# A change to a kernel

A Trainium2 kernel in raw Bass for eight cores. Each change is traced through the code before it is run; then its result is given, and at the end why.

## The inputs

From the reference program:

~~~python
D_MODEL = 1024
BATCH = 4
SEQ = 4096
DEPTH = 1
DN_HEADS = 4
DN_HEAD_K = 128
DN_HEAD_V = 128
DN_CONV = 4
DN_CHUNK = 64
DF_HEADS = 4
DF_HEAD = 64
DF_BLOCK = 128
ROPE_THETA = 500000.0
ROPE_DIM = DF_HEAD // 4
FFN_DIM = 2816
FFN_CONV = 3
EPS = 1e-6
POS_OFFSET_MAX = 1024
DN_QK = DN_HEADS * DN_HEAD_K
DN_V = DN_HEADS * DN_HEAD_V
DF_QK = 2 * DF_HEADS * DF_HEAD
DF_V = DF_HEADS * 2 * DF_HEAD
MIX_WIDTH = DN_V + DF_V
IN_SIZES = (DN_QK, DN_QK, DN_V, DN_V, DN_HEADS, DN_HEADS, DF_QK, DF_QK, DF_V)
IN_WIDTH = sum(IN_SIZES)
IN_SPLITS = tuple(sum(IN_SIZES[:i + 1]) for i in range(len(IN_SIZES) - 1))
def setup_inputs(seed: int = 0) -> dict:
    key = jax.random.key(seed)
    ks = jax.random.split(key, 24)
    f32 = jnp.float32
    L = DEPTH
    def nrm(k, shape, scale):
        return jax.random.normal(k, shape, f32) * scale
    def gain(k, n):
        return 1.0 + 0.02 * jax.random.normal(k, (L, n), f32)
    x = jax.random.normal(ks[0], (BATCH, SEQ, D_MODEL), f32)
    offset = jax.random.randint(ks[1], (BATCH, 1), 0, POS_OFFSET_MAX, dtype=jnp.int32)
    positions = offset + jnp.arange(SEQ, dtype=jnp.int32)[None, :]
    dt = jnp.exp(jax.random.uniform(ks[2], (L, DN_HEADS), f32, math.log(1e-3), math.log(1e-1)))
    dn_dt_bias = dt + jnp.log(-jnp.expm1(-dt))
    dn_a_log = jnp.log(jax.random.uniform(ks[3], (L, DN_HEADS), f32, 1.0, 16.0))
    return {
        'x': x,
        'positions': positions,
        'norm1_w': gain(ks[4], D_MODEL),
        'w_in': nrm(ks[5], (L, D_MODEL, IN_WIDTH), D_MODEL ** -0.5),
        'dn_conv_w': nrm(ks[6], (L, DN_CONV, 2 * DN_QK + DN_V), DN_CONV ** -0.5),
        'dn_a_log': dn_a_log,
        'dn_dt_bias': dn_dt_bias,
        'dn_norm_w': gain(ks[7], DN_HEAD_V),
        'df_q_norm_w': gain(ks[8], DF_HEAD),
        'df_k_norm_w': gain(ks[9], DF_HEAD),
        'df_lambda_q1': nrm(ks[10], (L, DF_HEAD), 0.1),
        'df_lambda_k1': nrm(ks[11], (L, DF_HEAD), 0.1),
        'df_lambda_q2': nrm(ks[12], (L, DF_HEAD), 0.1),
        'df_lambda_k2': nrm(ks[13], (L, DF_HEAD), 0.1),
        'df_subln_w': gain(ks[14], 2 * DF_HEAD),
        'w_out': nrm(ks[15], (L, MIX_WIDTH, D_MODEL), MIX_WIDTH ** -0.5),
        'norm2_w': gain(ks[16], D_MODEL),
        'w_up': nrm(ks[17], (L, D_MODEL, 2 * FFN_DIM), D_MODEL ** -0.5),
        'ffn_conv_w': nrm(ks[18], (L, FFN_CONV, 2 * FFN_DIM), FFN_CONV ** -0.5),
        'ffn_conv_b': nrm(ks[19], (L, 2 * FFN_DIM), 0.02),
        'w_down': nrm(ks[20], (L, FFN_DIM, D_MODEL), FFN_DIM ** -0.5),
    }
~~~

## The kernel

This version passes the check below. Parts that the changes do not touch are left out, as marked.

~~~python
import contextlib
import math
import numpy as np
import ml_dtypes
import concourse.bass as bass
import concourse.mybir as mybir
from concourse.bass_utils import run_bass_kernel_spmd
F32 = mybir.dt.float32
BF16 = mybir.dt.bfloat16
I32 = mybir.dt.int32
F32R = mybir.dt.float32r
ALU = mybir.AluOpType
# ... lines 13 to 17 left out
NOB = 17
# ... lines 19 to 24 left out
    def __init__(self, sem, events, step=1):
        self.sem = sem
        self.at = {}
# ... lines 28 to 34 left out
    def step(self, key, engine, ns, rank, after=(), banks=(), table=None, late=100):
        self.steps[key] = (engine, ns, rank, after, banks, table, late)
    def run(self):
        self.order, self.engine, self.bank, self.freed, self.end = {}, {}, {}, {}, {}
        steps = self.steps
        left, follow = {}, {}
        for key, (engine, ns, rank, after, banks, table, late) in steps.items():
# ... lines 42 to 101 left out
def build_program():
# ... lines 103 to 118 left out
    P, A, V, G, SP = nc.tensor, nc.scalar, nc.vector, nc.gpsimd, nc.sync
    es = contextlib.ExitStack()
    def sem(name):
        return es.enter_context(nc.semaphore(name))
    def tally(name, events, step=1):
        return Tally(sem(name), events, step)
    def sb(stack, name, shape, dt, side=None):
        return stack.enter_context(nc.sbuf_tensor(name, shape, dt, side=side))
    def bufs(stack, name, n, shape, dt):
        return [sb(stack, "%s_%d" % (name, i), shape, dt) for i in range(n)]
    def banks(stack, name, n, dt=F32):
        shape = [128, 512] if dt == F32 else [128, 1024]
        return [stack.enter_context(nc.psum_tensor("%s_%d" % (name, i), shape, dt)) for i in range(n)]
# ... lines 132 to 139 left out
    mixA = sb(rs_, "mixA", [128, NOB * 512], BF16, side="right")
# ... lines 141 to 147 left out
    identb = cb[:, 0:128]
# ... lines 149 to 157 left out
    ph = contextlib.ExitStack()
# ... lines 159 to 204 left out
    mixB = sb(rs_, "mixB", [128, NOB * 512], BF16, side="right")
    at = contextlib.ExitStack()
# ... lines 207 to 210 left out
    ph = contextlib.ExitStack()
# ... lines 212 to 220 left out
    sqd = bufs(ph, "sqd", 2, [128, 512], BF16)
    rsd = bufs(ph, "rsd", 2, [128, 512], F32)
    qn = bufs(ph, "qn", 2, [128, 512], BF16)
    u1 = bufs(ph, "u1", 2, [128, 512], F32)
    u2 = bufs(ph, "u2", 2, [128, 512], F32)
    df_ps = banks(ph, "dfps", 3)
    dn_nrm = banks(ph, "dfnrm", 2)
    df_rot = banks(ph, "dfrot", 2)
    df_v = banks(ph, "dfv", 1)
    ph.close()
    ph = contextlib.ExitStack()
    Wo = sb(rs_, "Wo", [128, 8 * 1024], BF16, side="right")
    NPT = 5
    PT = bufs(ph, "PT", NPT, [128, 1024], BF16)
    raw = sb(ph, "raw", [128, 1024], F32)
    hPT = sb(ph, "hPT", [128, 256], BF16)
    PaccP = bufs(ph, "PaP", 2, [128, 1024], BF16)
    PaccO = bufs(ph, "PaO", 2, [128, 1024], BF16)
    rec = sb(ph, "rec", [128, 1024], F32)
    rms = sb(ph, "rms", [128, 512], F32)
    osqd = sb(ph, "osqd", [128, 512], BF16)
    pO = wide_banks(ph, "pO", 1)[0]
    SLOT = wide_banks(ph, "slot", 3)
    ph.close()
    at.close()
# ... lines 246 to 252 stand in the diff
    Wd = sb(fh, "Wd", [128, 11 * 1024], BF16)
    ph = contextlib.ExitStack()
    w2r = sb(ph, "w2r", [128, D], F32)
    xr = bufs(ph, "xr", 3, [128, D], F32)
    hr = hts
    hsq = sb(ph, "hsq", [128, D], BF16)
# ... lines 259 to 265 stand in the diff
    wup1 = sb(ph, "wup1", [128, 11 * 2048], BF16)
    uacc = [bufs(ph, "uacc%d" % a, 2, [128, 384], F32) for a in range(3)]
    sgt = bufs(ph, "sg", 2, [128, 384], F32)
    actT = [bufs(ph, "act%d" % a, 11, [128, 384], BF16) for a in range(2)]
    up_ps = banks(ph, "upps", 6)
    dn_ps2 = banks(ph, "downps", 2)
    ph.close()
    fh.close()
    def wup(pas, i, w, k):
        if pas == 0:
            t, j, n = (wbuf, i, 9) if i < 9 else (wup0b, i - 9, 2)
        else:
            t, j, n = wup1, i, 11
        o = ((k * 2 + w) * n + j) * 128
        return t[:, o:o + 128]
    const_in = sem("const_in")
    setup = tally("setup", ["expA", "negA", "l1", "s1", "l2", "s2", "expl", "lam", "onesr", "subln"])
    pool_setup = sem("pool_setup")
    phase = sem("phase")
    KC, QC, VC, ZC = (4, 5, 6, 7), (0, 1, 2, 3), (8, 9, 10, 11), (12, 13, 14, 15)
    TTS = range(8)
    def own_tile(tt):
        return tt >= 3
    def own(c):
        return c >= OB0
    def tile_chains(tt):
# ... lines 292 to 307 left out
    for b in range(NB):
        tt = b // 4
        at = b - 6.5
        step(("xl", b), "sp", 100, at, [("xn", b - 3)], late=4500 if b >= 4 else 9000)
        step(("sq", b), "act", 1060, at, [("xl", b), ("xT", b - 2), ("xn", b - 4)])
        step(("xln", b), "act", 210, at, [("sq", b)], table="exp")
# ... lines 314 to 318 left out
    for tt in TTS:
        at = 4 * tt - 4.8
# ... lines 321 to 331 left out
        for i, cc in enumerate(chains):
            at = 4 * tt - 4.7 + 3.0 * i / len(chains)
            N = 512 - first_col(tt, cc)
            f = wide[N]
# ... lines 336 to 346 left out
            if N == 512:
# ... lines 348 to 350 left out
            step(("t0", tt, cc), "dve", 490 * f, at + 0.1, [("st", tt, cc), ("hi", tt, cc)] + acc_free)
# ... lines 352 to 358 left out
            else:
# ... lines 360 to 362 left out
                step(("nm", tt, cc), "pe", 300 * f, at + 0.2, [("q2", tt, cc)] + ([("mu",) + qks[m - 3]] if m >= 3 else []), banks=[("proj", [("ln", tt, cc)])])
                step(("ln", tt, cc), "act", 600 * f, at + 0.2, [("nm", tt, cc)] + ([("mu",) + qks[m - 3]] if m >= 3 else []), table="exp")
                step(("rx", tt, cc), "act", 630 * f, at + 0.2, [("ln", tt, cc)], table="exp")
# ... lines 366 to 369 left out
        at = 4 * tt - 2.9
# ... lines 371 to 378 left out
        at = c - 2.6
# ... lines 380 to 415 left out
        at = c - 0.3
# ... lines 417 to 433 left out
    on = {e: tally("dn_" + e, plan.order[e]) for e in ("pe", "act", "dve", "pool")}
# ... lines 435 to 456 left out
        per = 2 if own_tile(tt) else 1
# ... lines 458 to 483 left out
    rp_dve = tally("rp_dve", [e for tt in TTS for e in [("pc", tt), ("rm", tt)] + [(s, tt, t) for t in range(2) for s in ("a", "ni", "nf", "sb")]])
    rp_act = tally("rp_act", [("sin", tt, t) for tt in TTS for t in range(2)])
    ev = []
    df_walk(lambda n: ev.append(("proj", n)), lambda n: ev.append(("pn", n)), lambda b: ev.append(("v", b)), lambda n: ev.append(("pq", n)), lambda tt: None)
    df_pe = tally("df_pe", ev)
    ev = []
    df_walk(lambda n: ev.append(("sqd", n)), lambda n: ev.extend([("ln", n), ("rs", n)]), lambda b: ev.append(("v", b)), lambda n: None, lambda tt: None)
    df_act = tally("df_act", ev)
    df_dve = tally("df_dve", [e for n in range(NDF + 1) for e in ([("qn", n)] if n < NDF else []) + ([(s, n - 1) for s in ("u1", "u2", "add")] if n > 0 else [])])
# ... lines 493 to 522 left out
    at_pe = tally("at_pe", ev)
    uses = [e for e in ev if e[0] not in ("O", "hO")]
    use_n = {e: n for n, e in enumerate(uses)}
    at_act = tally("at_act", [a for e in uses for a in {"hS": [("hP",)], "S": [("P",) + e[1:]], "den": [("dl",) + e[1:], ("dr",) + e[1:]], "ms": [("ml",) + e[1:], ("mr",) + e[1:]]}[e[0]]])
# ... lines 527 to 536 left out
            if t - 2 in ms_step:
                mix(ms_step[t - 2])
    ev = []
    dve_at_walk(lambda: ev.append(("hm",)), lambda p: ev.extend(([("m", p)] if pairs[p][1] >= groups[pairs[p][0]][2] else []) + [("acc", p)]),
                lambda g: ev.append(("raw", g)), lambda g: ev.extend([("o", g), ("oc", g)]), lambda g: ev.append(("mix", g)))
    at_dve = tally("at_dve", ev)
    at_pool = tally("at_pool", [("sq", g) for g in range(NG)])
    def slot(e):
        return SLOT[use_n[e] % 3]
    def slot_free(e):
        n = use_n[e] - 3
        return at_act.at[({"hS": "hP", "S": "P", "den": "dl", "ms": "ml"}[uses[n][0]],) + uses[n][1:]] if n >= 0 else 0
    def both(t):
        return t[:, :].rearrange("p (m t) -> p m t", m=2)
    def of_group(t, g):
        return t[:, 0:16] if g == 0 else t[:, 0:1024]
    def of_map(t, g, m):
        if g == 0:
            return t[:, 0:16].rearrange("p (h m t) -> p h m t", m=2, t=2)[:, :, m, :]
        return t[:, m * 512:(m + 1) * 512].rearrange("p (b t) -> p b t", t=128)
    def of_one(t, g):
        return t[:, 0:8].rearrange("p (h t) -> p h t", t=2) if g == 0 else t[:, 0:512].rearrange("p (b t) -> p b t", t=128)
    OBS = range(NOB)
    def rows(ob):
        return slice(0, 2) if ob == 0 else slice(0, 128)
    wo_in = sem("wo_in")
# ... lines 563 to 574 stand in the diff
    wup0b_in = sem("wup0b_in")
    wd_in = sem("wd_in")
    h_in = [sem("h_in%d" % j) for j in range(3)]
    h_out = [sem("h_out%d" % j) for j in range(3)]
    DEFER = 3
    def ff_walk(up, down):
        for pas in range(2):
            for tt in range(NFT):
                for i in range(11):
                    up(pas, tt, i)
                    if i == DEFER and (tt > 0 or pas > 0):
                        down(*((pas, tt - 1) if tt > 0 else (pas - 1, NFT - 1)))
        down(1, NFT - 1)
    def ff_blocks(tt):
        return [(FT[tt][0] // 128 + j, j) for j in range(FT[tt][1] // 128)]
    def down_of(pas, tt):
        return [(pas, ob) for ob, j in ff_blocks(tt)]
    ff_pairs = [(pas, tt, i) for pas in range(2) for tt in range(NFT) for i in range(11)]
    ff_n = {e: n for n, e in enumerate(ff_pairs)}
    ff_downs = [(pas, ob) for pas in range(2) for ob in range(16)]
    ff_dn = {e: n for n, e in enumerate(ff_downs)}
    ev = []
    ff_walk(lambda pas, tt, i: ev.extend(("up", pas, tt, i, w) for w in range(2)),
            lambda pas, tt: ev.extend(("dn", pas, ob, h) for ob, j in ff_blocks(tt) for h in range(2)))
    f_pe = tally("f_pe", ev)
    f_act = tally("f_act", [e for n, p in enumerate(ff_pairs + [None]) for e in
# ... lines 601 to 610 left out
    f_dve = tally("f_dve", ev + [("res",) + e + (h,) for e in down_of(1, NFT - 1) for h in range(2)])
# ... lines 612 to 625 left out
    def pe_xT(b):
# ... lines 627 to 629 left out
        for k in range(8):
            ins = P.transpose(out=pT[:, k * 128:(k + 1) * 128], in_=xn[b % 2][:, k * 128:(k + 1) * 128], identity=identb)
        signal(ins, "xT", b)
    def pe_gb(tt):
        ps = proj_bank("gb", tt)
# ... lines 635 to 643 left out
        ps = proj_bank("pj", tt, cc)
# ... lines 645 to 656 left out
    def pe_vT(tt, cc):
# ... lines 658 to 660 left out
        for j in range(4):
            ins = P.transpose(out=pT[:, hs(j)], in_=silb[v_n[tt, cc] % 2][:, hs(j)], identity=identb)
# ... lines 663 to 673 left out
        ps = core_bank("cs", tt)
# ... lines 675 to 687 left out
    def pe_fr(c):
# ... lines 689 to 693 left out
        for h in range(4):
            ins = P.transpose(out=pT[:, hs(h)], in_=kblk[:, hs(h)], identity=identb)
        signal(ins, "fr", c)
    def pe_ro(c):
        ps = core_bank("ro", c)
        pe_bank_free("ro", c)
        P.wait_ge(*done("g", c // 4))
        P.matmul(ps[:, :], lhsT=identb, rhs=negL, start=True, stop=False)
# ... lines 702 to 705 left out
        ps, kblk = core_bank("kk", c), chunk(kTt, c)
# ... lines 707 to 712 left out
    def pe_mT(c):
        ps = core_bank("mT", c)
        pe_bank_free("mT", c)
        P.wait_ge(*done("L0", c))
        for h in range(4):
            ins = P.transpose(out=ps[:, hs(h)], in_=Lt[c % 3][:, hs(h)].bitcast(F32), identity=identf)
        signal(ins, "mT", c)
    def pe_q(c, r):
# ... lines 721 to 725 left out
        elif r == 1:
# ... lines 727 to 729 left out
        elif r <= 5:
# ... lines 731 to 746 left out
    def pe_r2(c):
        ps = core_bank("r2", c)
        pe_bank_free("r2", c)
        P.wait_ge(*done("g", c // 4))
        P.matmul(ps[:, :], lhsT=identb, rhs=negT, start=True, stop=False)
# ... lines 752 to 755 left out
        ps = core_bank("eb", c)
# ... lines 757 to 762 left out
        ps, kblk, qblk = core_bank("qk", c), chunk(kTt, c), chunk(qTt, c)
# ... lines 764 to 770 left out
        ps, kblk = core_bank("W", c), chunk(kTt, c)
# ... lines 772 to 782 left out
        ps = core_bank("V", c)
# ... lines 784 to 790 left out
        ps = core_bank("S", c)
# ... lines 792 to 798 left out
        ps = core_bank("O", c)
# ... lines 800 to 850 left out
        ps = slot(("hS",))
# ... lines 852 to 860 left out
        ps = slot(("S", p))
        if use_n["S", p] >= 3:
            P.wait_ge(at_act.sem, slot_free(("S", p)))
# ... lines 864 to 880 left out
            P.wait_ge(at_act.sem, at_act.at["P", p])
# ... lines 882 to 885 left out
        ins.then_inc(at_pe.sem, 1)
    def pe_den(g):
        ps = slot(("den", g))
        P.wait_ge(at_act.sem, slot_free(("den", g)))
        if g == 0:
            P.wait_ge(at_dve.sem, at_dve.at[("hm",)])
            for kb in range(16):
                ins = P.matmul(ps[:, 0:16], lhsT=pval[:, :], rhs=hPT[:, kb * 16:(kb + 1) * 16], start=(kb == 0), stop=(kb == 15))
        else:
            P.wait_ge(at_dve.sem, at_dve.at["acc", g_last[g]])
            for m in range(2):
                hf = slice(m * 512, (m + 1) * 512)
                P.matmul(ps[:, hf], lhsT=pval[:, :], rhs=PaccP[g % 2][:, hf], start=True, stop=False)
                ins = P.matmul(ps[:, hf], lhsT=onesb, rhs=PaccO[g % 2][:, hf], start=False, stop=True)
        ins.then_inc(at_pe.sem, 1)
    def pe_ms(g):
        n = 8 if g == 0 else 512
        P.wait_ge(at_act.sem, slot_free(("ms", g)))
        P.wait_ge(at_pool.sem, at_pool.at["sq", g])
        P.matmul(slot(("ms", g))[:, 0:n], lhsT=ones128, rhs=osqd[:, 0:n], start=True, stop=True).then_inc(at_pe.sem, 1)
    def pe_wo(ob):
        for half in range(2):
            n = 2 * ob + half
            if n >= 6:
                P.wait_ge(o_dve.sem, o_dve.at["res", (n - 6) // 2, n % 2])
            for m in range(8):
# ... lines 912 to 923 stand in the diff
        n = ff_n[pas, tt, i]
        if (tt, i) == (0, 0):
            P.wait_ge(wup_in[pas], 16 * 16)
        if (pas, tt, i) == (0, 0, 9):
            P.wait_ge(wup0b_in, 16 * 16)
        if n >= 3:
            for w in range(2):
                P.wait_ge(f_dve.sem, f_dve.at[("c",) + ff_pairs[n - 3] + (0, w)])
# ... lines 932 to 938 stand in the diff
        if tt == 0:
            P.wait_ge(wd_in, 16 * 11 * (pas + 1))
        for ob, j in ff_blocks(tt):
            for half in range(2):
                if (pas, ob) != (0, 0):
                    P.wait_ge(f_dve.sem, f_dve.at["res", *ff_downs[ff_dn[pas, ob] - 1], half])
                for i in range(11):
                    ins = P.matmul(dn_ps2[half][:, :], lhsT=actT[(pas * NFT + tt) % 2][i][:, j * 128:(j + 1) * 128], rhs=Wd[:, i * 1024 + half * 512:i * 1024 + (half + 1) * 512], start=(i == 0), stop=(i == 10))
                ins.then_inc(f_pe.sem, 1)
    def pe_program():
        P.wait_ge(const_in, 48)
        pe_dn()
        phase_end(P, 1)
        df_walk(pe_df_proj, pe_df_norm, pe_df_values, pe_df_rot, lambda tt: None)
        phase_end(P, 2)
# ... lines 954 to 964 stand in the diff
    def act_sq(b):
        A.wait_ge(x_in[b % 3], 16 * (b // 3 + 1))
        if b >= 2:
            A.wait_ge(*done("xT", b - 2))
        if b >= 4:
            A.wait_ge(*done("xn", b - 4))
        signal(A.activation(out=xn[b % 2][:], in_=xt[b % 3][:], func=AF.Square, accum_out=ss[b % 4][:, 0:1]), "sq", b)
    def act_xln(b):
        A.wait_ge(*done("sq", b))
        signal(A.activation(out=ss[b % 4][:, 1:2], in_=ss[b % 4][:, 0:1], func=AF.Ln, bias=EPS, scale=1.0 / D), "xln", b)
    def act_xrs(b):
        A.wait_ge(*done("xln", b))
        signal(A.activation(out=ss[b % 4][:, 2:3], in_=ss[b % 4][:, 1:2], func=AF.Exp, scale=-0.5), "xrs", b)
    def act_xnT(b):
        tt, j = b // 4, b % 4
        A.wait_ge(*done("xT", b))
        if j == 0 and tt > 0:
            A.wait_ge(xs_out, 16 * tt)
            A.wait_ge(*done("gb", tt - 1))
            A.wait_ge(*done("pj", tt - 1, tile_chains(tt - 1)[-1]))
        signal(A.activation(out=xnT3[:, :, j * 128:(j + 1) * 128], in_=as_bf(proj_bank("xT", b)).rearrange("p (k t) -> p k t", k=8), func=AF.Copy), "xnT", b)
    def act_ge1(tt):
        s_ = small[tt % 2]
        A.wait_ge(*done("dt", tt))
        signal(A.activation(out=s_[:, 16:32], in_=s_[:, 0:16], func=AF.Exp), "ge1", tt)
    def act_gsp(tt):
        s_ = small[tt % 2]
        A.wait_ge(*done("ge1", tt))
        signal(A.activation(out=s_[:, 32:48], in_=s_[:, 16:32], func=AF.Ln, bias=1.0), "gsp", tt)
# ... lines 994 to 996 left out
        signal(A.activation(out=small[tt % 2][:, 48:64].rearrange("p (j c) -> p j c", c=4), in_=ps3[:, :, 4:8], func=AF.Exp, scale=-1.0), "ge2", tt)
# ... lines 998 to 1000 left out
        signal(A.activation(out=s_[:, 64:80], in_=s_[:, 48:64], func=AF.Ln, bias=1.0), "gbl", tt)
    def act_gbt(tt):
        A.wait_ge(*done("gbl", tt))
        signal(A.activation(out=bbuf[:, tt * 16:tt * 16 + 16], in_=small[tt % 2][:, 64:80], func=AF.Exp, scale=-1.0), "gbt", tt)
# ... lines 1005 to 1010 left out
        signal(A.activation(out=d3, in_=proj_bank("pj", tt, cc)[:, c0:512].rearrange("p (b t) -> p b t", t=128), func=AF.Silu), "zs", tt, cc)
    def act_st(tt, cc):
# ... lines 1013 to 1019 left out
        signal(A.activation(out=stg[n % 3][:, p0 + 3:515], in_=proj_bank("pj", tt, cc)[:, p0:512], func=AF.Copy), "st", tt, cc)
# ... lines 1021 to 1031 left out
    def act_ln(tt, cc):
# ... lines 1033 to 1037 left out
        signal(A.activation(out=rsb[m % 3][:, c0:512], in_=proj_bank("nm", tt, cc)[:, c0:512], func=AF.Ln, bias=EPS, scale=1.0), "ln", tt, cc)
    def act_rx(tt, cc):
        r_ = rsb[qk_n[tt, cc] % 3][:, first_col(tt, cc):512]
        A.wait_ge(*done("ln", tt, cc))
# ... lines 1042 to 1058 left out
        signal(A.activation(out=sc[tt % 2][:, 0:64], in_=core_bank("cs", tt)[:, 0:64], func=AF.Exp), "sx", tt)
    def act_sy(tt):
        A.wait_ge(*done("cs", tt))
        act_scale_free(tt)
        signal(A.activation(out=sc[tt % 2][:, 80:112], in_=core_bank("cs", tt)[:, 48:80], func=AF.Copy), "sy", tt)
# ... lines 1064 to 1077 left out
    def act_M0(c):
# ... lines 1079 to 1081 left out
        signal(A.activation(out=m_of(c), in_=heads(core_bank("mT", c)[:, :]), func=AF.Copy), "M0", c)
    def act_me(c):
        A.wait_ge(*done("q", c, 0))
        A.wait_ge(*done("R0", c))
        signal(A.activation(out=m_of(c), in_=heads(core_bank("q", c, 0)[:, :]), func=AF.Copy), "me", c)
    def act_ma(c, r):
        A.wait_ge(*done("q", c, r))
        signal(A.activation(out=m_of(c)[:, 0:2, :], in_=half(core_bank("q", c, r), 0), func=AF.Copy), "ma", c, r)
    def act_mb(c, r):
        A.wait_ge(*done("q", c, r))
        A.wait_ge(*done("rb", c, r))
        signal(A.activation(out=m_of(c)[:, 2:4, :], in_=half(core_bank("q", c, r, i=1), 0), func=AF.Copy), "mb", c, r)
    def act_le(c, r):
        A.wait_ge(*done("q", c, r))
        signal(A.activation(out=Lt[c % 3][:], in_=core_bank("q", c, r, i=2 if r < 5 else 1)[:, :], func=AF.Copy), "le", c, r)
# ... lines 1097 to 1104 left out
    def act_vn(c):
# ... lines 1106 to 1110 left out
        signal(A.activation(out=vn[c % 2][:], in_=core_bank("V", c)[:, :], func=AF.Copy), "vn", c)
    def act_Sb(c):
# ... lines 1113 to 1117 left out
        signal(A.activation(out=Sbf[c % 2][:], in_=S32[:], func=AF.Copy), "Sb", c)
# ... lines 1119 to 1122 left out
        signal(A.activation(out=osq[:], in_=core_bank("O", c)[:, :], func=AF.Square), "o2", c)
# ... lines 1124 to 1127 left out
        signal(A.activation(out=rsO[:], in_=core_bank("on", c)[:, :], func=AF.Ln, bias=EPS, scale=1.0), "ol", c)
    def act_or(c):
        A.wait_ge(*done("ol", c))
        signal(A.activation(out=rsO[:], in_=rsO[:], func=AF.Exp, scale=-0.5), "or", c)
    ACT_STEPS = {"sq": act_sq, "xln": act_xln, "xrs": act_xrs, "xnT": act_xnT, "ge1": act_ge1, "gsp": act_gsp, "ge2": act_ge2, "gbl": act_gbl, "gbt": act_gbt,
                 "zs": act_zs, "st": act_st, "si": act_si, "ln": act_ln, "rx": act_rx, "sx": act_sx, "sy": act_sy, "E1": act_E1, "M0": act_M0, "me": act_me,
# ... lines 1134 to 1141 left out
            A.wait_ge(rp_dve.sem, rp_dve.at["sb", tt, 1])
# ... lines 1143 to 1149 left out
        A.activation(out=sqd[n % 2][:, a0:512], in_=df_ps[n % 3][:, a0:512], func=AF.Square).then_inc(df_act.sem, 1)
    def act_df_norm(n):
# ... lines 1152 to 1155 left out
        A.activation(out=rsd[n % 2][:, a0:512], in_=dn_nrm[n % 2][:, a0:512], func=AF.Ln, bias=EPS, scale=1.0).then_inc(df_act.sem, 1)
        A.wait_ge(df_act.sem, df_act.at["ln", n])
        A.activation(out=rsd[n % 2][:, a0:512], in_=rsd[n % 2][:, a0:512], func=AF.Exp, scale=-0.5).then_inc(df_act.sem, 1)
    def act_df_values(b):
        A.wait_ge(df_pe.sem, df_pe.at["v", b])
        A.activation(out=Vd[:, b * 512:(b + 1) * 512], in_=df_v[0][:, :], func=AF.Copy).then_inc(df_act.sem, 1)
    def act_halo():
        A.wait_ge(at_pe.sem, at_pe.at[("hS",)])
        A.activation(out=hPT[:], in_=slot(("hS",))[:, 0:256], func=AF.Exp, scale=0.125).then_inc(at_act.sem, 1)
    def act_exp(p):
        off = pair_off(p)
        A.wait_ge(at_pe.sem, at_pe.at["S", p])
# ... lines 1168 to 1171 left out
            A.activation(out=PT[p % NPT][:], in_=slot(("S", p))[:], func=AF.Exp, scale=0.125).then_inc(at_act.sem, 1)
        else:
            A.activation(out=both(PT[p % NPT])[:, :, off:512], in_=both(slot(("S", p)))[:, :, off:512], func=AF.Exp, scale=0.125).then_inc(at_act.sem, 1)
    def act_den(g):
        A.wait_ge(at_pe.sem, at_pe.at["den", g])
        if g > 0:
            A.wait_ge(at_dve.sem, at_dve.at["o", g - 1])
        A.activation(out=of_group(rec, g), in_=of_group(slot(("den", g)), g), func=AF.Ln, bias=1e-30, scale=1.0).then_inc(at_act.sem, 1)
        A.wait_ge(at_act.sem, at_act.at["dl", g])
        A.activation(out=of_group(rec, g), in_=of_group(rec, g), func=AF.Exp, scale=-1.0).then_inc(at_act.sem, 1)
    def act_ms(g):
        n = 8 if g == 0 else 512
        A.wait_ge(at_pe.sem, at_pe.at["ms", g])
        A.activation(out=rms[:, 0:n], in_=slot(("ms", g))[:, 0:n], func=AF.Ln, bias=EPS, scale=1.0).then_inc(at_act.sem, 1)
        A.wait_ge(at_act.sem, at_act.at["ml", g])
        A.activation(out=rms[:, 0:n], in_=rms[:, 0:n], func=AF.Exp, scale=-0.5).then_inc(at_act.sem, 1)
    def act_hn(ob):
        s_ = hss[ob % 3]
        A.wait_ge(o_dve.sem, o_dve.at["res", ob, 1])
        if ob > 0:
            A.wait_ge(o_act.sem, o_act.at["sq", ob - 1])
        if ob >= 3:
            A.wait_ge(o_dve.sem, o_dve.at["hn", ob - 3])
        r = rows(ob)
        A.activation(out=hsq[r, :], in_=hr[ob % 3][r, :], func=AF.Square, accum_out=s_[r, 0:1]).then_inc(o_act.sem, 1)
        A.wait_ge(o_act.sem, o_act.at["sq", ob])
# ... lines 1198 to 1210 stand in the diff
        for w in range(2):
            c = pas * 11 + i + 22 * w
            wc = 72 + c * 3
            A.wait_ge(f_pe.sem, f_pe.at["up", pas, tt, i, w])
            if n >= 3:
                old = ff_pairs[n - 3]
                if w == 0:
                    A.wait_ge(f_act.sem, f_act.at[("sg",) + old])
                A.wait_ge(f_dve.sem, f_dve.at[("act",) + old])
            A.activation(out=uacc[n % 3][w][:, 0:N], in_=up_ps[(2 * n + w) % 6][:, 2:N + 2], func=AF.Identity, scale=pp[:, wc + 2:wc + 3], bias=pp[:, 204 + c:205 + c]).then_inc(f_act.sem, 1)
    def act_ff_gate(pas, tt, i):
        n = ff_n[pas, tt, i]
        N = FT[tt][1]
        A.wait_ge(f_dve.sem, f_dve.at["c", pas, tt, i, 0, 0])
        if n >= 2:
            A.wait_ge(f_dve.sem, f_dve.at[("act",) + ff_pairs[n - 2]])
        A.activation(out=sgt[n % 2][:, 0:N], in_=uacc[n % 3][0][:, 0:N], func=AF.Silu).then_inc(f_act.sem, 1)
    def act_program():
        A.wait_ge(pp_in, 16)
        A.activation(out=misc[:, 0:4], in_=pp[:, 248:252], func=AF.Exp).then_inc(setup.sem, 1)
        A.wait_ge(setup.sem, setup.at["s2"])
        A.activation(out=misc[:, 5:7], in_=misc[:, 5:7], func=AF.Exp).then_inc(setup.sem, 1)
        act_dn()
        phase_end(A, 1)
        df_walk(act_df_proj, act_df_norm, act_df_values, lambda n: None, act_rope)
        phase_end(A, 2)
        at_walk(act_halo, act_exp, lambda: None, lambda p: None, act_den, act_ms)
        phase_end(A, 3)
# ... lines 1239 to 1246 stand in the diff
            act_ff_up(*ff_pairs[n])
            act_ff_gate(*ff_pairs[n - 1])
        act_ff_gate(*ff_pairs[-1])
        phase_end(A, 5)
    def dve_xn(b):
        if b == 0:
            V.wait_ge(w1_in, 16)
        V.wait_ge(*done("xrs", b))
        if b >= 2:
            V.wait_ge(*done("xT", b - 2))
        signal(V.scalar_tensor_tensor(out=xn[b % 2][:], in0=xt[b % 3][:], scalar=ss[b % 4][:, 2:3], in1=w1r[:], op0=ALU.mult, op1=ALU.mult), "xn", b)
    def dve_dt(tt):
        ps3 = proj_bank("gb", tt)[:, 0:32].rearrange("p (j c) -> p j c", c=8)
        V.wait_ge(*done("gb", tt))
        if tt >= 2:
            V.wait_ge(*done("gbt", tt - 2))
            V.wait_ge(*done("g", tt - 2))
            V.wait_ge(*done("lb", tt - 2))
        signal(V.tensor_tensor(out=small[tt % 2][:, 0:16].rearrange("p (j c) -> p j c", c=4), in0=ps3[:, :, 0:4], in1=pp[:, 252:256].unsqueeze(1).broadcast_to([128, 4, 4]), op=ALU.add), "dt", tt)
    def dve_g(tt):
        V.wait_ge(*done("gsp", tt))
        signal(V.tensor_tensor(out=gbuf[:, tt * 16:tt * 16 + 16].rearrange("p (j c) -> p j c", c=4), in0=small[tt % 2][:, 32:48].rearrange("p (j c) -> p j c", c=4), in1=misc[:, 0:4].unsqueeze(1).broadcast_to([128, 4, 4]), op=ALU.mult), "g", tt)
    def dve_lb(tt):
        V.wait_ge(*done("gbl", tt))
        signal(V.tensor_scalar(out=lbuf[:, tt * 16:tt * 16 + 16], in0=small[tt % 2][:, 64:80], scalar1=-1.0, scalar2=None, op0=ALU.mult), "lb", tt)
    def dve_tap(j, tt, cc):
# ... lines 1273 to 1276 left out
        if j == 0:
# ... lines 1278 to 1282 left out
            signal(V.tensor_scalar(out=ac[:, c0:512], in0=sg[:, c0:512], scalar1=pp[:, wc:wc + 1], scalar2=None, op0=ALU.mult), "t0", tt, cc)
# ... lines 1284 to 1294 left out
        signal(V.tensor_tensor(out=d3, in0=as_bf(proj_bank("vT", tt, cc))[:, 0:512].rearrange("p (j t) -> p j t", j=4), in1=each(b4), op=ALU.mult), "vt", tt, cc)
# ... lines 1296 to 1299 left out
        signal(V.tensor_scalar(out=sc[tt % 2][:, 64:80], in0=sc[tt % 2][:, 48:64], scalar1=-1.0, scalar2=None, op0=ALU.mult), "nb", tt)
# ... lines 1301 to 1305 left out
        signal(V.tensor_tensor(out=heads(kdec[c % 3][:]), in0=heads(as_bf(core_bank("fr", c))[:, 0:512]), in1=each(scale(c, "behind", 0, 4)), op=ALU.mult), "kd", c)
# ... lines 1307 to 1311 left out
        signal(V.tensor_tensor(out=Lt[c % 3][:], in0=core_bank("kk", c)[:, :], in1=E1[c % 3][:], op=ALU.mult), "L0", c)
    def dve_le(c, r):
        V.wait_ge(*done("q", c, r))
        signal(V.tensor_copy(out=Lt[c % 3][:], in_=core_bank("q", c, r, i=1 if r == 0 else 2)[:, :]), "le", c, r)
# ... lines 1316 to 1318 left out
        signal(V.tensor_tensor(out=R, in0=half(core_bank("q", c, r, i=1), 1), in1=R, op=ALU.add), "rb", c, r)
# ... lines 1320 to 1322 left out
        signal(V.tensor_tensor(out=R, in0=half(core_bank("q", c, r), 1), in1=R, op=ALU.add), "ra", c, r)
# ... lines 1324 to 1336 left out
        signal(V.tensor_tensor(out=inT[c % 3][:], in0=core_bank("qk", c)[:, :], in1=E2[c % 2][:], op=ALU.mult), "in", c)
# ... lines 1338 to 1343 left out
        signal(V.tensor_tensor(out=qdT[c % 3][:], in0=chunk(qTt, c), in1=core_bank("eb", c)[:, :], op=ALU.mult), "qd", c)
# ... lines 1345 to 1367 left out
        signal(V.scalar_tensor_tensor(out=mixA[:, (c - OB0) * 512:(c - OB0 + 1) * 512], in0=core_bank("O", c)[:, :], scalar=pp[:, 64:65], in1=rz[:], op0=ALU.mult, op1=ALU.mult), "mix", c)
    DVE_STEPS = {"xn": dve_xn, "dt": dve_dt, "g": dve_g, "lb": dve_lb, "vt": dve_vt, "nb": dve_nb, "kd": dve_kd, "L0": dve_L0, "le": dve_le, "rb": dve_rb,
                 "ra": dve_ra, "re": dve_re, "in": dve_in, "qd": dve_qd, "X": dve_X, "Su": dve_Su, "mix": dve_mix}
    def dve_dn():
        for kind, *i in plan.order["dve"]:
            if kind in ("t0", "t1", "t2", "t3"):
# ... lines 1374 to 1379 left out
        V.tensor_copy(out=rang[:], in_=posi[:]).then_inc(dve.sem, 1)
        V.wait_ge(dve.sem, dve.at["pc", tt])
        V.tensor_scalar(out=rang[:], in0=rang[:], scalar1=pp[:, 68:69], scalar2=1.0 / TWO_PI, op0=ALU.mult, op1=ALU.mult).then_inc(dve.sem, 1)
# ... lines 1383 to 1396 left out
    def dve_df_norm(n):
# ... lines 1398 to 1400 left out
        V.wait_ge(df_act.sem, df_act.at["rs", n])
        if n >= 2:
            V.wait_ge(df_pe.sem, df_pe.at["pq", n - 2])
        V.scalar_tensor_tensor(out=qn[n % 2][:, a0:512], in0=df_ps[n % 3][:, a0:512], scalar=pp[:, wcol:wcol + 1], in1=rsd[n % 2][:, a0:512], op0=ALU.mult, op1=ALU.mult).then_inc(df_dve.sem, 1)
    def dve_df_rot(n):
# ... lines 1406 to 1410 left out
        V.tensor_tensor(out=u1[i2][:, a0:512], in0=df_rot[i2][:, a0:512], in1=Stab[tt % 2][:, a0:512], op=ALU.mult).then_inc(df_dve.sem, 1)
        V.tensor_tensor(out=u2[i2][:, a0:512], in0=qn[i2][:, a0:512], in1=Ctab[tt % 2][:, a0:512], op=ALU.mult).then_inc(df_dve.sem, 1)
        if cc >= 4:
            o_ap = kTd[:, hp * 4096 + tt * 512:hp * 4096 + (tt + 1) * 512]
        elif tt == 3:
# ... lines 1416 to 1425 left out
        V.tensor_tensor(out=o_ap, in0=u1[i2][:, a0:512], in1=u2[i2][:, a0:512], op=ALU.add).then_inc(df_dve.sem, 1)
# ... lines 1427 to 1429 left out
        V.tensor_tensor(out=diag, in0=diag, in1=maskIb[:, 126:128].unsqueeze(1).broadcast_to([128, 8, 2]), op=ALU.mult).then_inc(at_dve.sem, 1)
# ... lines 1431 to 1455 left out
        if g >= 1:
            V.wait_ge(at_dve.sem, at_dve.at["mix", g - 1])
        V.tensor_copy(out=of_group(raw, g), in_=of_group(pO, g)).then_inc(at_dve.sem, 1)
    def dve_o(g):
        V.wait_ge(at_act.sem, at_act.at["dr", g])
        V.wait_ge(at_dve.sem, at_dve.at["raw", g])
        V.tensor_tensor(out=of_group(raw, g), in0=of_group(raw, g), in1=of_group(rec, g), op=ALU.mult).then_inc(at_dve.sem, 1)
        V.wait_ge(at_dve.sem, at_dve.at["o", g])
        V.scalar_tensor_tensor(out=of_map(raw, g, 0), in0=of_map(raw, g, 1), scalar=misc[:, 4:5], in1=of_map(raw, g, 0), op0=ALU.mult, op1=ALU.add).then_inc(at_dve.sem, 1)
    def dve_close(g):
        if g == 0:
            dst = mixB[:, 0:512].rearrange("p (h t) -> p h t", t=128)[:, :, 126:128]
        else:
            hp, q0, kd = groups[g]
            b0 = 1 + q0 // 128
            dst = mixB[:, :].rearrange("p (b m t) -> p b m t", m=4, t=128)[:, b0:b0 + 4, hp, :]
        V.wait_ge(at_act.sem, at_act.at["mr", g])
        V.scalar_tensor_tensor(out=dst, in0=of_map(raw, g, 0), scalar=misc[:, 7:8], in1=of_one(rms, g), op0=ALU.mult, op1=ALU.mult).then_inc(at_dve.sem, 1)
    def dve_res(ob):
        V.wait_ge(xr_in[ob % 3], 16 * (ob // 3 + 1))
        if ob >= 4:
            V.wait_ge(hr_out[ob % 3], 16 * ((ob - 1) // 3))
        for half in range(2):
            hf = slice(half * 512, (half + 1) * 512)
            V.wait_ge(o_pe.sem, o_pe.at["mm", ob, half])
            r = rows(ob)
# ... lines 1482 to 1489 stand in the diff
        n = ff_n[pas, tt, i]
        N = FT[tt][1]
        for j in (1, 0):
            for w in range(2):
                wc = 72 + (pas * 11 + i + 22 * w) * 3
                if j == 1:
                    V.wait_ge(f_act.sem, f_act.at["ac%d" % w, pas, tt, i])
                else:
                    V.wait_ge(f_dve.sem, f_dve.at["c", pas, tt, i, 1, w])
                V.scalar_tensor_tensor(out=uacc[n % 3][w][:, 0:N], in0=up_ps[(2 * n + w) % 6][:, j:j + N], scalar=pp[:, wc + j:wc + j + 1], in1=uacc[n % 3][w][:, 0:N], op0=ALU.mult, op1=ALU.add).then_inc(f_dve.sem, 1)
    def dve_ff_act(pas, tt, i):
        n = ff_n[pas, tt, i]
        N = FT[tt][1]
        V.wait_ge(f_act.sem, f_act.at["sg", pas, tt, i])
        V.wait_ge(f_dve.sem, f_dve.at["c", pas, tt, i, 0, 1])
        if i == 0 and pas * NFT + tt >= 2:
            n2 = pas * NFT + tt - 2
            V.wait_ge(f_pe.sem, f_pe.at[last_down(n2 // NFT, n2 % NFT)])
        V.tensor_tensor(out=actT[(pas * NFT + tt) % 2][i][:, 0:N], in0=uacc[n % 3][1][:, 0:N], in1=sgt[n % 2][:, 0:N], op=ALU.mult).then_inc(f_dve.sem, 1)
    def dve_ff_down(pas, tt):
        for ob, j in ff_blocks(tt):
            n = ff_dn[pas, ob]
            V.wait_ge(h_in[n % 3], 16 * (n // 3 + 1))
            for half in range(2):
                hf = slice(half * 512, (half + 1) * 512)
                V.wait_ge(f_pe.sem, f_pe.at["dn", pas, ob, half])
                V.tensor_tensor(out=hts[n % 3][:, hf], in0=dn_ps2[half][:, :], in1=hts[n % 3][:, hf], op=ALU.add).then_inc(f_dve.sem, 1)
    def dve_program():
# ... lines 1518 to 1541 left out
        for ob in range(1, NOB):
            dve_res(ob)
            dve_hn(ob - 1)
        dve_hn(NOB - 1)
# ... lines 1546 to 1648 left out
        pool_wup(wbuf, 0, 9, 0, wup_in[0])
        for g in range(NG):
            pool_sq(g)
        phase_end(G, 3)
        pool_wup(wup0b, 9, 2, 0, wup0b_in)
        pool_wd(0)
        phase_end(G, 4)
        pool_wup(wup1, 0, 11, 1, wup_in[1])
        G.wait_ge(f_pe.sem, f_pe.at[last_down(0, NFT - 1)])
        pool_wd(1)
        phase_end(G, 5)
    def sp_ff_load(n):
        pas, ob = ff_downs[n]
        if n >= 3:
            SP.wait_ge(h_out[n % 3], 16 * (n // 3))
        if pas == 1:
            SP.wait_ge(h_out[ff_dn[0, ob] % 3], 16 * (ff_dn[0, ob] // 3 + 1))
        SP.dma_start(out=hts[n % 3][:], in_=out_d[ob * 128:(ob + 1) * 128, :]).then_inc(h_in[n % 3], 16)
    def sp_ff_store(n):
        pas, ob = ff_downs[n]
        SP.wait_ge(f_dve.sem, f_dve.at["res", pas, ob, 1])
        SP.dma_start(out=out_d[ob * 128:(ob + 1) * 128, :], in_=hts[n % 3][:]).then_inc(h_out[n % 3], 16)
    def sp_load(b):
        if b >= 3:
            SP.wait_ge(*done("xn", b - 3))
        SP.dma_start(out=xt[b % 3][:], in_=xl[b * 128:(b + 1) * 128, :]).then_inc(x_in[b % 3], 16)
# ... lines 1675 to 1680 stand in the diff
    def sp_program():
        sp_load(0)
        SP.dma_start(out=pp[:], in_=pp_d[:, :]).then_inc(pp_in, 16)
        SP.dma_start(out=w1r[:], in_=nw_d[0:1, :].partition_broadcast(128)).then_inc(w1_in, 16)
        SP.dma_start(out=cb[:], in_=cb_d[:, :]).then_inc(const_in, 16)
        sp_load(1)
        sp_load(2)
        SP.dma_start(out=cf[:], in_=cf_d[:, :]).then_inc(const_in, 16)
        SP.dma_start(out=pval[:], in_=pval_d[:, :]).then_inc(const_in, 16)
        for kind, *i in plan.order["sp"]:
            if kind == "xl" and i[0] >= 3:
                sp_load(*i)
            elif kind == "xs":
                sp_keep(*i)
        SP.wait_ge(xs_out, 16 * 8)
        SP.wait_ge(*done(*LAST_PJ))
        SP.dma_start(out=xs[0][:], in_=xs_d[0]).then_inc(xs_in[0], 16)
        phase_end(SP, 1)
        for tt in TTS:
            if tt > 0:
                SP.wait_ge(rp_dve.sem, rp_dve.at["pc", tt - 1])
            SP.dma_start(out=posi[:], in_=posl[0:1, tt * 512:(tt + 1) * 512].partition_broadcast(128)).then_inc(pos_in, 16)
            if tt >= 2:
                SP.wait_ge(df_pe.sem, max(df_pe.at["proj", df_last[tt - 2]], df_pe.at["v", 4 * (tt - 2) + 3]))
            if tt > 0:
                SP.dma_start(out=xs[tt % 2][:], in_=xs_d[tt]).then_inc(xs_in[tt % 2], 16)
        phase_end(SP, 2)
        phase_end(SP, 3)
        SP.dma_start(out=w2r[:], in_=nw_d[1:2, :].partition_broadcast(128)).then_inc(w2_in, 16)
        for ob in OBS:
            if ob >= 3:
                SP.wait_ge(o_dve.sem, o_dve.at["res", ob - 3, 1])
            t0 = OB0 * 128 + 126 if ob == 0 else (OB0 + ob) * 128
# ... lines 1714 to 1721 stand in the diff
        ND = len(ff_downs)
        for n in range(3):
            sp_ff_load(n)
        for n in range(ND):
            sp_ff_store(n)
            if n + 3 < ND:
                sp_ff_load(n + 3)
        for r in range(3):
            SP.wait_ge(h_out[r], 16 * len([n for n in range(ND) if n % 3 == r]))
        phase_end(SP, 5)
    pe_program()
    act_program()
    dve_program()
    pool_program()
    sp_program()
    es.close()
    return nc
def _consts():
    p = np.arange(128)
    ident = np.eye(128, dtype=np.float32)
    tri = (p[:, None] <= p[None, :]).astype(np.float32)
    below = (p[:, None] > p[None, :]).astype(np.float32)
    cf = np.concatenate([ident, tri, np.ones((128, 128), np.float32), -tri, below], axis=1)
    neg_l = np.tile(np.where(p[None, :] < p[:, None], 0.0, -1e30).astype(np.float32), (1, 4))
    neg_t = np.tile(np.where(p[None, :] >= p[:, None], 0.0, -1e30).astype(np.float32), (1, 4))
# ... lines 1747 to 1823 left out
~~~

## The check

Each version is built for the chip and then run in the instruction-level simulator with its race detector on. The run must end, and the outputs must be finite and agree with the reference within bounds. A version can fail by a data race, a semaphore race, a deadlock, NaN or inf, wrong values, a read of memory that it has not written, or a refusal by the build. The simulator fills memory that was never written with NaN and refuses most reads of bytes that still belong to an earlier tile. The race detector takes semaphore waits and drains, with what follows from them, as order. Queue order serves between TensorE's matmuls and transposes, except in the row-tile case below; on another engine it does not order a compute instruction's write after an earlier compute instruction's read, whatever the distance. It also counts as data races, when nothing orders them, two engines on one PSUM bank and 32-partition quadrant, reads included; two matmuls from different row tiles of one tiling mode into one bank and quadrant; and two Pool instructions in which different Q7 cores both read or both write the same 16 partitions, the cores being counted from each operand's start partition. A wait on an engine's compute instruction covers its earlier compute instructions. Most reads of SBUF or PSUM bytes last written under another tensor's name are refused, padding included.

## Change 1, to the kernel above

~~~diff
--- before.py
+++ after.py
@@ -246,7 +246,9 @@
     FT = [(0, 384), (384, 384), (768, 384), (1152, 384), (1536, 384), (1920, 128)]
     NFT = len(FT)
     fh = contextlib.ExitStack()
-    hnT = sb(fh, "hnT", [128, 8 * 2050], BF16)
+    HT0 = 16
+    HTW = HT0 + 2048
+    hnT = sb(fh, "hnT", [128, 8 * HTW], BF16)
     hnT3 = hnT[:, :].rearrange("p (k t) -> p k t", k=8)
     hts = bufs(fh, "ht", 3, [128, D], F32)
     wup0b = sb(fh, "wup0b", [128, 2 * 2048], BF16)
@@ -259,7 +261,7 @@
     hn = bufs(ph, "hn", 2, [128, D], BF16)
     hss = bufs(ph, "hss", 3, [128, 4], F32)
     wo_ps = banks(ph, "wops", 6)
-    wo_pb = banks(ph, "wopb", 2, BF16)
+    wo_pb = banks(ph, "wopb", 1, BF16)
     ph.close()
     rs_.close()
     ph = contextlib.ExitStack()
@@ -563,12 +565,10 @@
     w2_in = sem("w2_in")
     xr_in = [sem("xr_in%d" % i) for i in range(3)]
     hr_out = [sem("hr_out%d" % i) for i in range(3)]
-    o_pe_ev = [("mm", 0, 0), ("mm", 0, 1)]
-    for ob in range(1, NOB):
-        o_pe_ev += [("mm", ob, 0), ("mm", ob, 1), ("hT", ob - 1)]
-    o_pe = tally("o_pe", o_pe_ev + [("hT", NOB - 1)])
+    o_pe = tally("o_pe", [e for ob in range(NOB) for e in [("mm", ob, 0), ("mm", ob, 1)] + ([("hT", 0)] if ob == 2 else [])])
+    hT_in = [sem("hT_in%d" % i) for i in range(2)]
     o_act = tally("o_act", [e for ob in range(NOB + 1) for e in
-                            ([(s, ob) for s in ("sq", "ln", "rs")] if ob < NOB else []) + ([("hnT", ob - 1)] if ob > 0 else [])])
+                            ([(s, ob) for s in ("sq", "ln", "rs")] if ob < NOB else []) + ([("hnT", 0)] if ob == 2 else [])])
     o_dve = tally("o_dve", [e for ob in range(NOB + 1) for e in
                             ([("res", ob, 0), ("res", ob, 1)] if ob < NOB else []) + ([("hn", ob - 1)] if ob > 0 else [])])
     wup_in = [sem("wup_in%d" % pas) for pas in range(2)]
@@ -912,12 +912,10 @@
                 mix = mixA if m < 4 else mixB
                 ins = P.matmul(wo_ps[n % 6][rows(ob), :], lhsT=mix[:, (ob * 4 + m % 4) * 128 + (126 if ob == 0 else 0):(ob * 4 + m % 4 + 1) * 128], rhs=Wo[:, m * 1024 + half * 512:m * 1024 + (half + 1) * 512], start=(m == 0), stop=(m == 7))
             ins.then_inc(o_pe.sem, 1)
-    def pe_hT(ob):
-        P.wait_ge(o_dve.sem, o_dve.at["hn", ob])
-        if ob >= 2:
-            P.wait_ge(o_act.sem, o_act.at["hnT", ob - 2])
+    def pe_hT():
+        P.wait_ge(o_dve.sem, o_dve.at["hn", 0])
         for k in range(8):
-            ins = P.transpose(out=wo_pb[ob % 2][:, k * 128:k * 128 + rows(ob).stop], in_=hn[ob % 2][rows(ob), k * 128:(k + 1) * 128], identity=identb[rows(ob), rows(ob)])
+            ins = P.transpose(out=wo_pb[0][:, k * 128:k * 128 + 2], in_=hn[0][rows(0), k * 128:(k + 1) * 128], identity=identb[rows(0), rows(0)])
         ins.then_inc(o_pe.sem, 1)
     def pe_ff_up(pas, tt, i):
         t0, N = FT[tt]
@@ -932,7 +930,7 @@
         for w in range(2):
             ps = up_ps[(2 * n + w) % 6]
             for k in range(8):
-                ins = P.matmul(ps[:, 0:N + 2], lhsT=wup(pas, i, w, k), rhs=hnT[:, k * 2050 + t0:k * 2050 + t0 + N + 2], start=(k == 0), stop=(k == 7))
+                ins = P.matmul(ps[:, 0:N + 2], lhsT=wup(pas, i, w, k), rhs=hnT[:, k * HTW + HT0 - 2 + t0:k * HTW + HT0 + t0 + N], start=(k == 0), stop=(k == 7))
             ins.then_inc(f_pe.sem, 1)
     def pe_ff_down(pas, tt):
         P.wait_ge(f_dve.sem, f_dve.at["act", pas, tt, 10])
@@ -954,11 +952,10 @@
         at_walk(pe_halo_score, pe_score, pe_halo_value, pe_value, pe_den, pe_ms)
         phase_end(P, 3)
         P.wait_ge(wo_in, 16 * 8)
-        pe_wo(0)
-        for ob in range(1, NOB):
+        for ob in range(NOB):
             pe_wo(ob)
-            pe_hT(ob - 1)
-        pe_hT(NOB - 1)
+            if ob == 2:
+                pe_hT()
         phase_end(P, 4)
         ff_walk(pe_ff_up, pe_ff_down)
         phase_end(P, 5)
@@ -1198,13 +1195,9 @@
         A.activation(out=s_[r, 1:2], in_=s_[r, 0:1], func=AF.Ln, bias=EPS, scale=1.0 / D).then_inc(o_act.sem, 1)
         A.wait_ge(o_act.sem, o_act.at["ln", ob])
         A.activation(out=s_[r, 2:3], in_=s_[r, 1:2], func=AF.Exp, scale=-0.5).then_inc(o_act.sem, 1)
-    def act_hnT(ob):
-        A.wait_ge(o_pe.sem, o_pe.at["hT", ob])
-        pT3 = wo_pb[ob % 2][:, :].rearrange("p (k t) -> p k t", k=8)
-        if ob == 0:
-            A.activation(out=hnT3[:, :, 0:2], in_=pT3[:, :, 0:2], func=AF.Copy).then_inc(o_act.sem, 1)
-        else:
-            A.activation(out=hnT3[:, :, 2 + (ob - 1) * 128:2 + ob * 128], in_=pT3, func=AF.Copy).then_inc(o_act.sem, 1)
+    def act_hnT():
+        A.wait_ge(o_pe.sem, o_pe.at["hT", 0])
+        A.activation(out=hnT3[:, :, HT0 - 2:HT0], in_=wo_pb[0][:, :].rearrange("p (k t) -> p k t", k=8)[:, :, 0:2], func=AF.Copy).then_inc(o_act.sem, 1)
     def act_ff_up(pas, tt, i):
         t0, N = FT[tt]
         n = ff_n[pas, tt, i]
@@ -1239,8 +1232,8 @@
         for ob in range(NOB + 1):
             if ob < NOB:
                 act_hn(ob)
-            if ob > 0:
-                act_hnT(ob - 1)
+            if ob == 2:
+                act_hnT()
         phase_end(A, 4)
         act_ff_up(*ff_pairs[0])
         for n in range(1, len(ff_pairs)):
@@ -1482,8 +1475,10 @@
             V.tensor_tensor(out=hr[ob % 3][r, hf], in0=wo_ps[(2 * ob + half) % 6][r, :], in1=xr[ob % 3][r, hf], op=ALU.add).then_inc(o_dve.sem, 1)
     def dve_hn(ob):
         V.wait_ge(o_act.sem, o_act.at["rs", ob])
-        if ob >= 2:
-            V.wait_ge(o_pe.sem, o_pe.at["hT", ob - 2])
+        if ob == 2:
+            V.wait_ge(o_pe.sem, o_pe.at["hT", 0])
+        elif ob > 2:
+            V.wait_ge(hT_in[ob % 2], 16 * ((ob - 1) // 2))
         r = rows(ob)
         V.scalar_tensor_tensor(out=hn[ob % 2][r, :], in0=hr[ob % 3][r, :], scalar=hss[ob % 3][r, 2:3], in1=w2r[r, :], op0=ALU.mult, op1=ALU.mult).then_inc(o_dve.sem, 1)
     def dve_ff_up(pas, tt, i):
@@ -1675,6 +1670,9 @@
     def sp_keep(tt):
         SP.wait_ge(*done("xnT", 4 * tt + 3))
         SP.dma_start(out=xs_d[tt], in_=xnT[:]).then_inc(xs_out, 16)
+    def sp_hT(ob):
+        SP.wait_ge(o_dve.sem, o_dve.at["hn", ob])
+        SP.dma_start(out=hnT3[:, :, HT0 + (ob - 1) * 128:HT0 + ob * 128], in_=hn[ob % 2][:], transpose=True).then_inc(hT_in[ob % 2], 16)
     def sp_keep_h(ob):
         SP.wait_ge(o_dve.sem, o_dve.at["res", ob, 1])
         SP.dma_start(out=out_d[(ob - 1) * 128:ob * 128, :], in_=hr[ob % 3][:]).then_inc(hr_out[ob % 3], 16)
@@ -1714,8 +1712,12 @@
             SP.dma_start(out=xr[ob % 3][rows(ob), :], in_=xl[t0:(OB0 + ob + 1) * 128, :]).then_inc(xr_in[ob % 3], 16)
             if ob >= 3:
                 sp_keep_h(ob - 2)
-        sp_keep_h(NOB - 2)
-        sp_keep_h(NOB - 1)
+                sp_hT(ob - 2)
+        for ob in (NOB - 2, NOB - 1):
+            sp_keep_h(ob)
+            sp_hT(ob)
+        for r in range(2):
+            SP.wait_ge(hT_in[r], 16 * 8)
         phase_end(SP, 4)
         for r in range(3):
             SP.wait_ge(hr_out[r], 16 * len([ob for ob in range(1, NOB) if ob % 3 == r]))
~~~

### Trace

1. Hunks in order.
- `hnT` goes from 8 x 2050 to 8 x 2064 bf16 columns (`HT0 = 16`, `HTW = 2064`).
- `wo_pb` goes from two PSUM banks to one.
- `o_pe` keeps only `("hT", 0)`, after block 2's matmuls; new semaphores `hT_in[0..1]`; `o_act` keeps only `("hnT", 0)`, after block 2's norm events.
- `pe_hT` becomes a two-row transpose of block 0 into `wo_pb[0]`.
- `pe_ff_up` reads `hnT` with the new pitch and offset.
- `pe_program` issues `pe_hT` after `pe_wo(2)`.
- `act_hnT` writes columns 14 and 15 of each k; `act_program` calls it at `ob == 2`.
- `dve_hn` takes new waits before it overwrites `hn[ob % 2]`.
- `sp_hT` is new: a transposing DMA from `hn` to `hnT3`.
- The SP loop issues `sp_hT` after each `sp_keep_h` and waits for both `hT_in` before the phase end.

2. Layout. The DMA for block ob writes columns 16+(ob-1)*128 to 16+ob*128: ob=1 gives 16..143, ob=8 gives 912..1039, ob=16 gives 1936..2063, which ends exactly at `HTW`. ACT writes 14..15. `rhs=hnT[:, k * HTW + HT0 - 2 + t0:k * HTW + HT0 + t0 + N]` reads 14..399 for tt=0, 1166..1551 for (1152, 384), and 1934..2063 for (1920, 128). Width is N+2 each time. Columns 0..13 are never written, and no slice reaches them. Every read byte has a writer under the name `hnT`.

3. Is the transpose operand legal? Both sides are bf16 in SBUF, SP is an HWDGE queue, and partitions are 128. The Trainium skill's "DMA: Bandwidth & Descriptors" asks for a 2-byte dtype, an SBUF destination, a partition dim that is a multiple of 16, and 32-byte alignment. Offset 16 columns is 32 bytes, 128 columns are 256 bytes, and pitch 2064 x 2 = 4128 = 129 x 32. The base address of `hnT` depends on allocations that are left out; the tensor's own size, 33024 bytes, is a multiple of 32, so it shifts nothing behind it off 32.

4. Which element lands where? The source is [128 t, 1024] and the destination [128 p, 8 k, 128 t]. The matmul contracts p within chunk k, so hnT[p,k,t] must equal hn[t, k*128+p]. That is the natural reading of a transpose of eight 128x128 blocks; how the builder maps a three-dim destination is not printed. This stays a residual risk, not a finding.

5. Two transposing streams corrupt each other according to the same page. All printed transposing DMAs come from SP, one stream. The Pool steps printed in this phase, `pool_wup` and `pool_wd`, load weights; their bodies are left out. No remote write is visible.

6. Tally order. PE issues mm(0), mm(1), mm(2), hT, mm(3) and so on; the comprehension emits `("hT", 0)` after `("mm", 2, 1)`. ACT at ob=2 runs sq, ln, rs, then hnT; the list puts `("hnT", 0)` after the rs of 2. Both agree.

7. `hn` reuse. hn(2) overwrites `hn[0]` and waits `o_pe.at["hT", 0]`, the last reader of block 0. hn(3) waits `hT_in[1]` >= 16*(2//2) = 16, the transpose of 1. hn(4) waits `hT_in[0]` >= 16, the transpose of 2. hn(9) waits `hT_in[1]` >= 64: blocks 1, 3, 5, 7. hn(15) waits 16*7: blocks 1 to 13 odd. hn(16) waits 16*7 on `hT_in[0]`: blocks 2 to 14 even. Every wait covers the buffer's previous reader.

8. Can two DMAs fill one `hT_in` count together? `sp_hT(3)` waits `("hn", 3)`, and hn(3) itself waited for 16 on `hT_in[1]`. So a semaphore's next DMA is issued only after the previous one has landed. Final counts are 8 each, odd 1..15 and even 2..16, matching `16 * 8`. No semaphore race.

9. Deleted waits: the old PE `hT(ob)` waited for hn(ob), and mm(ob+3) came behind it, which ordered hn(ob)'s read of `hr[ob % 3]` before res(ob+3)'s write. DVE queue order does not give that. What replaces it? SP runs `sp_hT(ob)` at its trip ob+2, waiting `("hn", ob)`. At trip ob+3 it then issues the `xr` load for ob+3, and res(ob+3) waits `xr_in[ob % 3]` for that load. For ob=1: hn(1), SP wait at trip 3, load 4 at trip 4, res(4). For ob=13: `sp_hT(13)` at trip 15, load 16 at trip 16, res(16). Closed for ob >= 1.

10. Block 0 has no `sp_hT`. Is res(3), writing `hr[0]`, ordered after hn(0)? `pe_hT` waits `("hn", 0)` and stands before `pe_wo(3)`; res(3) waits `o_pe.at["mm", 3, half]`, whose increments follow. Closed. ACT's Square read of `hr` is covered too, since hn(ob) waits `("rs", ob)`.

11. Other deleted waits: ACT's wait per block on hT also paced ACT. `hsq` is ordered by `("sq", ob - 1)`, `hss[ob % 3]` by `("hn", ob - 3)`. PE's `wo_ps` reuse still waits res. `hr` slots against the store wait `hr_out`. Nothing is left open.

12. Deadlock. SP at trip 3 issues load 3, the store of 1, then waits hn(1). hn(1) follows res(2), which needs load 2 (issued) and mm(2) (no dependence on hT). hn(2) follows res(3): load 3 issued, mm(3) after `pe_hT`, which needs hn(0), which follows res(1). res(4) needs `hr_out[1]` >= 16 from the store of 1, issued at trip 3. Middle: trip 9 waits hn(7), behind res(8), which needs load 8 and the store of 5, issued at trip 7. Last: `sp_hT(15)` waits hn(15), behind res(16), needing load 16 and the store of 13 from trip 15; `sp_hT(16)` then waits hn(16), which needs the transpose of 14. All already issued. No cycle. ACT's `act_hnT` needs only `pe_hT`.

13. PSUM and space. `wo_pb[0]` has one write group and one ACT reader ordered by `("hT", 0)`; a two-row output uses 2 columns per k, an even unit-step run on 4-byte words. ACT reads just those columns. SBUF grows by 224 bytes per partition; the total cannot be formed from the printed lines.

14. Next phase. SP waits both `hT_in` to 128 before `phase_end(SP, 4)`, so PE's reads of `hnT` and Pool's overwriting of the old `hn` space by `wup1` follow the transposes, provided `phase_end`, left out, is the barrier its use implies.

15. Weighing. No fault is found. The riskiest new access is the DMA's read of `hn` against DVE's overwrite, closed by `V.wait_ge(hT_in[ob % 2], 16 * ((ob - 1) // 2))`; the lost `hr` ordering is closed through SP's `("hn", ob)` wait and the `xr_in` load. What remains is the block mapping of the transpose and builder checks on its shape. The forecast is a pass.

Verdict before the run: it passes the check (chance of passing: 76 in 100).

### Result

The version passed the check. It also gave the right result on a Trainium2 chip.

## Why change 1 passed

A near version failed with a data race:

~~~text
RaceCondition: Single-core race (core 0)
WRITE(wup1) without proper synchronization with prior op READ(hn_0) that updates hT_in0 to 128, but this WRITE only waited on hT_in0 >= 112. Both are SDMA packets (numbered per (queue, engine) ring, over the whole run, in the order their producers registered them): prior is packets on HWDGE queue of SP (qSPDynamicHW) engines 0,1,2,3,4,5,6,7,8,9,10,11,12,13,14,15 (#110 on engine 0); current is packets on SWDGE queue 0 (qPoolDynamic) engines 0,1,2,3,4,5,6,7,8,9,10,11,12,13,14,15 (#121 on engine 0): different DMA queues, and nothing but a waited semaphore orders packets across queues. Remedy: wai [cut]
[cut]
~~~

From that version to this one:

~~~diff
--- before.py
+++ after.py
@@ -923,7 +923,4 @@
         if (tt, i) == (0, 0):
             P.wait_ge(wup_in[pas], 16 * 16)
-            if pas == 0:
-                P.wait_ge(hT_in[0], 16 * 8)
-                P.wait_ge(hT_in[1], 16 * 8)
         if (pas, tt, i) == (0, 0, 9):
             P.wait_ge(wup0b_in, 16 * 16)
@@ -1720,4 +1717,6 @@
             sp_keep_h(ob)
             sp_hT(ob)
+        for r in range(2):
+            SP.wait_ge(hT_in[r], 16 * 8)
         phase_end(SP, 4)
         for r in range(3):
~~~

The change makes SP's transposing DMA the last reader of `hn`, so, besides the reuse of `hn` inside the loop, two things now hang on `hT_in`: `hnT` must have landed before the up matmuls, and `hn` must have been read before the next phase reuses its bytes. The Trainium skill's DMA page says that only the full completion count shows that data has landed, and that queues do not order each other.

Inside the loop `dve_hn` waits `16 * ((ob - 1) // 2)`, which reaches 112 at ob 15 and 16. The last two transposes, of blocks 15 and 16, have no later `hn` write behind them. They are covered by `for r in range(2): SP.wait_ge(hT_in[r], 16 * 8)` before `phase_end(SP, 4)`.

The near version put the wait for 128 in `pe_ff_up`, on PE only. That protected the matmuls' reads of `hnT`, but Pool's `pool_wup(wup1, 0, 11, 1, wup_in[1])` after its own `phase_end(G, 4)` did not stand behind that PE wait, and so could overwrite `hn` before the last transposes had read it. The message names exactly that pair: WRITE(wup1) against READ(hn_0), 128 needed and 112 inherited, the 112 matching DVE's last wait. With SP waiting ahead of the phase end, Pool's write inherits 128. The body of `phase_end` is left out; the pass agrees with its being a barrier over the engines.

The trace in hindsight. Step 14 decided it: it names both uses of the final SP wait, PE's reads of `hnT` and Pool's `wup1` over the old `hn` space, and the near version's message shows that second pair. Step 15 ranks another access as riskiest, the DVE overwrite of `hn`; that one is closed too, by step 7's recounted waits.

Steps 7, 8 and 12 recount correctly: 16, 64 and 112, and eight transposes per semaphore.

Step 4 left the block mapping of the three-dim destination open; the pass and the chip run settle it. Step 3's base alignment and step 13's space total rested on left-out lines, as did step 14's `phase_end`; the build and the run settle them for this version.

To carry over. When a DMA replaces an engine as the last reader of a buffer, check that its completion, here the final count of each `hT_in`, is waited for ahead of the phase barrier, or behind it by each engine that reuses those bytes or by one whose later signal that engine waits for, so that every engine or queue that reuses those bytes stands behind it, and not only the engine that consumes the DMA's output.
